# A change to a kernel

A Trainium2 kernel in raw Bass. Each change is traced through the code before it is run; then its result is given, and at the end why.

## The inputs

From the reference program:

~~~python
D_MODEL = 1024
BATCH = 1
SEQ = 1024
DEPTH = 1
D_MIX = D_MODEL
D_ATTN = D_MIX // 2
D_POOL = D_MIX - D_ATTN
HEAD_DIM = 64
N_Q_HEADS = D_ATTN // HEAD_DIM
N_KV_HEADS = 2
Q_PER_KV = N_Q_HEADS // N_KV_HEADS
D_KV = N_KV_HEADS * HEAD_DIM
WINDOW = 128
BLOCK = 128
N_BUCKETS = 32
MAX_DISTANCE = 128
POOL_WINDOWS = (2, 4, 8, 16)
N_POOL_GROUPS = len(POOL_WINDOWS)
POOL_GROUP = D_POOL // N_POOL_GROUPS
D_IN = 2 * D_ATTN + 2 * D_KV + 2 * D_POOL
EPS = 1e-6
NEG = -1e30
CHUNK = 64
N_PREV_CHUNKS = 8
BAND_CHUNKS = N_PREV_CHUNKS + 1
N_HEADS = 16
D_ATTN_2 = N_HEADS * HEAD_DIM
D_CONV = D_MODEL
CONV_WIDTH = 3
MAX_REL = 256
D_FF = 4 * D_MODEL
N_BRANCHES = 2
NEG_INF = -1e30
_drawn_inputs = setup_inputs
def setup_inputs(seed=0):
    out = dict(first_inputs(seed))
    for name, value in second_inputs(seed + 1).items():
        if name != "x":
            out[name + "_2"] = value
    return out
def setup_inputs(seed=0):
    import zlib
    import numpy as np
    out = dict(_drawn_inputs(seed))
    spreads = {}
    factors = {'attn_sink': 8.0,
     'q_norm_g_2': 8.0,
     'k_norm_g_2': 8.0,
     'rel_bias_2': 3.345,
     'conv_b_2': 7.381,
     'b_gate_2': 8.0}
    for name, (base, spread) in spreads.items():
        noise = np.random.default_rng([zlib.crc32(name.encode()), seed]).standard_normal(out[name].shape)
        drawn = base * np.exp(spread * noise) if base else spread * noise
        out[name] = __import__('jax').numpy.asarray(drawn.astype(out[name].dtype))
    for name, factor in factors.items():
        out[name] = (out[name] * factor).astype(out[name].dtype)
    return out
~~~

## The kernel

This version passes the check below. Parts that the changes do not touch are left out, as marked.

~~~python
import concourse.bass as bass
from concourse import mybir
from contextlib import ExitStack
import numpy as np
P = 128
T = 1024
NT = T // P
D = 1024
KB = D // P
CW = 256
HD = 64
EPS = 1e-6
# ... lines 13 to 17 left out
AX = mybir.AxisListType
class Chain:
    def __init__(self, eng, sem, base=0):
        self.eng, self.sem, self.base, self.n = eng, sem, base, 0
# ... lines 22 to 32 left out
def program(nc, io, out):
    ctx = ExitStack()
    with ctx:
        def sb(stack, name, shape, dt=F32):
            return stack.enter_context(nc.sbuf_tensor(name, shape, dt))
        def sem(name):
            return ctx.enter_context(nc.semaphore(name))
# ... lines 40 to 50 left out
        a_hi = sb(ctx, "a_hi", [P, KB, T], F32R)
        a_lo = sb(ctx, "a_lo", [P, KB, T], F32R)
        w_raw = sb(ctx, "w_raw", [P, KB, CW])
        w_hi = [sb(ctx, f"w_hi{s}", [P, KB, CW], F32R) for s in range(2)]
        w_lo = [sb(ctx, f"w_lo{s}", [P, KB, CW], F32R) for s in range(2)]
        res = sb(ctx, "res", [P, 8, T])
# ... lines 57 to 59 left out
        ps = ctx.enter_context(nc.psum_tensor("ps", [P, 8, 512], F32))
# ... lines 61 to 95 left out
        def split_weights(pool, first, last, start, used, rolled=True):
# ... lines 97 to 123 left out
        def three_passes(out_of, lhs_hi, lhs_lo, rhs_hi, rhs_lo, outs, first, final):
            last = None
            for n, (lhs, rhs) in enumerate(((lhs_hi, rhs_hi), (lhs_hi, rhs_lo), (lhs_lo, rhs_hi))):
                for o in outs:
                    last = nc.tensor.matmul(out_of(o), lhs, rhs(o), start=first and n == 0, stop=final and n == 2)
            return last
# ... lines 130 to 134 left out
        def fm_unit(pe, n, slot, fb, u, psl):
# ... lines 136 to 138 left out
            for k in range(KB):
                cols = slice(fb * P, (fb + 1) * P)
                last = three_passes(lambda h: ps[:, 2 * psl + h, :], w_hi[slot][:, k, cols], w_lo[slot][:, k, cols],
# ... lines 142 to 150 left out
        def phase_fm(start, count, dst, conv=None):
# ... lines 152 to 155 left out
            with ExitStack() as mem, nc.Block() as block:
                stage = sb(mem, f"stage_fm{start}", [P, 2, T])
# ... lines 158 to 170 left out
                def _(pe):
                    pe_fm(pe, start, count, u0)
                @block.scalar
                def _(act):
# ... lines 175 to 204 left out
                if conv is not None:
                    @block.vector
                    def _(dve):
# ... lines 208 to 227 left out
        def phase_fm_gated(start, row0, add):
# ... lines 229 to 231 left out
            with ExitStack() as mem, nc.Block() as block:
# ... lines 233 to 240 left out
                def _(pe):
                    pe_fm(pe, start, count, u0)
                @block.scalar
                def _(act):
# ... lines 245 to 255 left out
                def _(dve):
                    with dve.Fori(0, count // 2) as i:
                        for q in range(4):
# ... lines 259 to 261 left out
                            dst = res[:, bass.ds(i * 4 + q, 1), :].rearrange("p a n -> p (a n)")
# ... lines 263 to 274 left out
        def tm_unit(t, bank, col, slot, b_hi, b_lo, ks):
            for k in ks:
                last = three_passes(lambda h: ps[:, bank, col:col + CW], b_hi[:, k, t * P:(t + 1) * P],
# ... lines 278 to 280 left out
        def tm_chunk(pe, n, slot, c, b_hi, b_lo, late=None):
# ... lines 282 to 295 left out
        def phase_tm(start, count, dst, col0, finish=None):
# ... lines 297 to 301 left out
            with ExitStack() as mem, nc.Block() as block:
                stage = sb(mem, f"stage_tm{start}", [P, 2, NT, CW])
# ... lines 304 to 311 left out
                def _(pe):
# ... lines 313 to 317 left out
                def _(dve):
# ... lines 319 to 327 left out
                def _(act):
# ... lines 329 to 342 left out
        with ExitStack() as mem, nc.Block() as block:
# ... lines 344 to 351 left out
            def _(sp):
                load_weights(sp, 0, 2)
            @block.gpsimd
            def _(pool):
# ... lines 356 to 364 left out
            def _(act):
# ... lines 366 to 372 left out
            def _(pe):
# ... lines 374 to 376 left out
            def _(dve):
# ... lines 378 to 394 left out
        def phase_norm(name, x_src, gain, out_start=None, post_gain=None, x_dst=None, next_start=None, next_dst=None,
# ... lines 396 to 402 left out
            first = 0 if leads else 1
            steps = NT + 8
            with ExitStack() as mem, nc.Block() as block:
# ... lines 406 to 410 left out
                stage = sb(mem, f"stage_{name}", [P, NT, 2 * CW]) if follows else None
# ... lines 412 to 418 left out
                def _(sp):
# ... lines 420 to 431 left out
                if count:
                    @block.gpsimd
                    def _(pool):
# ... lines 435 to 439 left out
                def _(act):
# ... lines 441 to 448 left out
                    def x_stats(t):
# ... lines 450 to 453 left out
                        if x_dst is not None:
                            act.dma_start(x_dst[t * P:(t + 1) * P, :], res[:, t, :]).then_inc(n_stored.sem, 16)
                        stats(res[:, t, :], t, norms - 1)
                    for s in range(first, steps + 1):
# ... lines 458 to 463 left out
                        if 0 <= t < NT:
                            act.wait_ge(*n_turned.at(t + 1))
                            nc.scalar.activation(a_hi[:, :, t * P:(t + 1) * P], both(t), ACT.Copy).then_inc(n_hi.sem, 1)
                        t = s - 9
                        if follows and 0 <= t < NT:
                            act.wait_ge(*n_pair.at(2 * t + 2))
                            nc.scalar.activation(stage[:, t, :], ps[:, 4 + t % 4, :], ACT.Copy).then_inc(n_pair_out.sem, 1)
                            act.wait_ge(*n_pair_out.at(t + 1))
                            act.dma_start(next_dst[t * P:(t + 1) * P, 0:2 * CW], stage[:, t, :]).then_inc(n_stored.sem, 16)
# ... lines 473 to 476 left out
                def _(dve):
# ... lines 478 to 491 left out
                    def unit_out(c, t):
                        dve.wait_ge(mm_tm, (c0 + c) * 8 + t + 1)
                        bank = t if c < 3 else 4 + t % 4
                        if post:
                            ins = nc.vector.tensor_copy(mt[:, t, c * CW:(c + 1) * CW], ps[:, bank, 0:CW])
                        else:
                            cols = res[:, t, c * CW:(c + 1) * CW]
                            ins = nc.vector.tensor_tensor(cols, ps[:, bank, 0:CW], cols, ALU.add)
                        ins.then_inc(ev_tm, 1)
# ... lines 501 to 507 left out
                    for s in range(first, steps):
# ... lines 509 to 514 left out
                        if post and 0 <= t < NT:
# ... lines 516 to 519 left out
                            nc.vector.tensor_tensor(res[:, t, :], res[:, t, :], mt[:, t, :], ALU.add).then_inc(n_added.sem, 1)
                        t = s - 2
                        if 0 <= t < NT:
# ... lines 523 to 527 left out
                            nc.vector.scalar_tensor_tensor(mt[:, t, :], res[:, t, :], r, g_pre[:, :],
                                                           ALU.mult, ALU.mult).then_inc(n_normed.sem, 1)
                        t = s - lag - 1
                        if 0 <= t < NT:
                            dve.wait_ge(*n_hi.at(t + 1))
                            nc.vector.tensor_tensor(a_lo[:, :, t * P:(t + 1) * P], both(t),
                                                    a_hi[:, :, t * P:(t + 1) * P].bitcast(F32), ALU.subtract).then_inc(n_lo.sem, 1)
                    chained[0] = link.n
                @block.tensor
                def _(pe):
# ... lines 538 to 541 left out
                    for s in range(first, steps):
                        if leads and s < NT:
                            before = 2 * 8 + 4 + s if s < 4 else 3 * 8 + s - 4
                            pe.wait_ge(ev_tm, 8 + c0 * 8 + before + 1)
                            tm_unit(s, 4 + s % 4, 0, (out_start + 3) % 2, a_hi, a_lo, range(KB)).then_inc(mm_tm, 1)
                        t = s - 8
                        if follows and 0 <= t < NT:
# ... lines 549 to 555 left out
                            for q in range(2):
                                tm_unit(t, 4 + t % 4, q * CW, (next_start + q) % 2, a_hi, a_lo, range(KB)).then_inc(n_pair.sem, 1)
                        t = s - lag
                        if 0 <= t < NT:
# ... lines 560 to 562 left out
                            for f in range(KB):
                                last = nc.tensor.transpose(ps[:, 2 * (t % 2) + f // 4, (f % 4) * P:(f % 4 + 1) * P],
                                                           mt[:, t, f * P:(f + 1) * P], ident[:, :])
                            last.then_inc(n_turned.sem, 1)
# ... lines 567 to 572 left out
        def phase_attention(name, pairs, src, q_col, k_col, v_col, grouped, back, fwd, ext, norm_gains, sinks,
# ... lines 574 to 576 left out
            STEPS = 16
            normed = norm_gains is not None
            S_BANK, PT_BANK, O_BANK, G_BANK, T_BANK = 0, 2, 4, 5, 7
            heads = 2 * pairs
            with ExitStack() as mem, nc.Block() as block:
                qk_raw = sb(mem, f"qk_raw_{name}", [P, NT, 2, HD])
# ... lines 583 to 586 left out
                v_st = sb(mem, f"v_st_{name}", [P, 2, NT, P], F32R)
                bias = sb(mem, f"bias_{name}", [P, 2, wmax])
                prob = sb(mem, f"prob_{name}", [P, 2, wmax])
                pt_hi = sb(mem, f"pt_hi_{name}", [P, nslot, 256], F32R)
                pt_lo = sb(mem, f"pt_lo_{name}", [P, nslot, 256], F32R)
                o_tmp = sb(mem, f"o_tmp_{name}", [HD, 256])
                square = sb(mem, f"square_{name}", [P, 512])
                stage = sb(mem, f"stage_{name}", [P, 2, 512])
                st = sb(mem, f"st_{name}", [P, 2, 7])
                hst = sb(mem, f"hst_{name}", [P, 6, 16])
                gains = sb(mem, f"gains_{name}", [P, 1])
                sink_t = sb(mem, f"sink_{name}", [P, 8])
                def S(n):
                    return sem(f"{n}_{name}")
                const_in, const_ok = S("const_in"), S("const_ok")
                head_in = S("head_in")
# ... lines 603 to 609 stand in the diff
                valued, o_half, o_done = S("valued"), S("o_half"), S("o_done")
                mm_h, ev_h = S("mm_h"), S("ev_h")
                st_h = [S("st_h0"), S("st_h1")]
                src_v = src.rearrange("(t p) n -> p t n", p=P)
                feed(block, w_start, 2 * w_pairs, lambda j: (mm_h, j * 4 + 4))
                if grouped:
                    bias_parts = [(0, P, 0, wmax)]
                else:
                    bias_parts = [(0, HD, 0, wmax - HD), (HD, P, HD, wmax)]
                n_const = 2 if normed else 1
# ... lines 620 to 629 stand in the diff
                    return ps[:, S_BANK:S_BANK + 2, 0:320] if nk == 5 else ps[:, S_BANK, 0:nk * P]
                def tile_view(tile, slot, c0, nk):
                    v = tile[:, slot, c0:c0 + nk * P]
                    return v.rearrange("p (a n) -> p a n", a=2) if nk == 5 else v
                def pt_groups(m):
                    k0, k1 = window(m % 8)
                    sl = k0 - (2 * ((m % 8) // 2) - back)
                    cols = slice((m % 2) * P, (m % 2 + 1) * P)
                    groups = [(sl, min(4, k1 - k0), PT_BANK, cols)]
                    if k1 - k0 > 4:
                        groups.append((sl + 4, k1 - k0 - 4, PT_BANK + 1, cols))
                    return groups
                @block.tensor
                def _(pe):
                    def scores(i, n, head_slot):
                        b = n % 8
                        k0, k1 = window(b)
                        pe.wait_ge(shifted, i * STEPS + (n + 1))
                        for kk in (k_hi, k_lo):
                            for bank, c0, c1 in pieces(k1 - k0):
                                last = nc.tensor.matmul(ps[:, S_BANK + bank, 0:c1 - c0],
                                                        q_st[:, head_slot, b * P:(b + 1) * P],
                                                        kk[:, head_slot, k0 * P + c0:k0 * P + c1],
                                                        start=kk is k_hi, stop=kk is k_lo)
                        last.then_inc(scored, 1)
                    def turn(i, m):
                        k0, k1 = window(m % 8)
                        pe.wait_ge(scaled, i * STEPS + (m + 1))
                        pe.wait_ge(lo_p, i * STEPS + (m + 1))
                        for j in range(k1 - k0):
                            last = nc.tensor.transpose(ps[:, PT_BANK + j // 4, (j % 4) * P:(j % 4 + 1) * P],
# ... lines 661 to 667 stand in the diff
                        for kb in range(first, last_kb + 1):
                            sl = kb - (2 * g - back)
                            for pt in (pt_hi, pt_lo):
                                last = nc.tensor.matmul(ps[:, O_BANK, 0:256], v_st[:, h, kb, :], pt[:, sl, :],
                                                        start=(kb == first and pt is pt_hi),
                                                        stop=(kb == last_kb and pt is pt_lo))
                        last.then_inc(valued, 1)
                    def round_(head, r):
                        if r == 0:
                            if normed:
                                pe.wait_ge(raw_ok, head + 1)
                            else:
                                pe.wait_ge(head_in, (head + 1) * 48)
                        pe.wait_ge(lo_r, head * 2 + (r + 1))
                        for t in range(4):
# ... lines 683 to 721 stand in the diff
                def _(act):
                    def load_head(head, k_off):
                        for raw, col in ((qk_raw[:, :, 0, :], head * HD + q_col), (qk_raw[:, :, 1, :], k_off + k_col),
                                         (v_raw[:, :, :], k_off + v_col)):
                            act.dma_start(raw, src_v[:, :, bass.ds(col, HD)]).then_inc(head_in, 16)
                    def load_bias(head, slot):
                        for p0, p1, c0, c1 in bias_parts:
                            act.dma_start(bias[p0:p1, slot, c0:c1],
                                          bass.AP(ext.tensor, head * (P * 768) + (p0 * 767 + 127 + c0),
                                                  [[767, p1 - p0], [1, c1 - c0]])).then_inc(bias_in[slot], 16)
                    def kv_of(i, plus):
# ... lines 733 to 735 left out
                    def root(head):
                        if normed:
                            act.wait_ge(sq_done, head + 1)
                            nc.scalar.activation(hst[:, 1, :], hst[:, 0, :], ACT.Sqrt, scale=1.0 / HD,
                                                 bias=eps_t[:, :]).then_inc(root_done, 1)
                    def round_hi(head, slot, r):
                        act.wait_ge(turned_r, head * 2 + (r + 1))
                        cols = slice(r * 512, (r + 1) * 512)
                        nc.scalar.activation(q_st[0:HD, slot, cols], ps[0:HD, T_BANK, :], ACT.Copy,
                                             scale=gains[0:HD, 0:1])
                        for side in (1, 0):
                            last = nc.scalar.activation(k_hi[side * HD:(side + 1) * HD, slot, cols],
                                                        ps[HD:P, T_BANK, :], ACT.Copy, scale=gains[HD:P, 0:1])
                        last.then_inc(hi_r, 1)
                    def v_high(head, slot):
                        act.wait_ge(head_in, (head + 1) * 48)
                        nc.scalar.activation(v_st[:, slot, :, 0:HD], v_raw[:, :, :], ACT.Copy).then_inc(hi_v, 1)
                    if normed:
                        for j in range(2):
                            act.dma_start(gains[j * HD:(j + 1) * HD, :], norm_gains[j].rearrange("(d o) -> d o", o=1)).then_inc(const_in, 16)
                    else:
                        act.dma_start(sink_t[:, :], sinks.partition_broadcast(P)).then_inc(const_in, 16)
                    load_head(0, 0)
                    load_bias(0, 0)
                    act.wait_ge(const_ok, 1)
                    root(0)
# ... lines 762 to 782 stand in the diff
                                s = n % 2
                                act.wait_ge(shifted, i * STEPS + (n + 2))
                                nc.scalar.activation(prob[:, s, 0:w], prob[:, s, 0:w], ACT.Exp,
                                                     bias=st[:, s, 1:2], accum_out=st[:, s, 2:3]).then_inc(exped, 1)
# ... lines 787 to 819 stand in the diff
                        act.wait_ge(st_h[s], 16 * (4 * w_pairs + 1))
                @block.vector
                def _(dve):
                    for s_, n_ in ((shifted, 1), (lo_p, 1), (o_done, 1), (valued, 1), (lo_r, 1), (ev_h, 2),
                                   (st_h[0], 16), (st_h[1], 16)):
                        dve.sem_inc(s_, n_)
                    for pt in (pt_hi, pt_lo):
                        nc.vector.memset(pt[:, nslot - 1, 0:P].bitcast(F32), 0.0)
                        nc.vector.memset(pt[:, 0, P:256].bitcast(F32), 0.0)
                    if not grouped:
                        nc.vector.memset(bias[0:HD, :, wmax - HD:wmax], NEG)
                        nc.vector.memset(bias[HD:P, :, 0:HD], NEG)
                    dve.wait_ge(const_in, 16 * n_const)
                    if normed:
                        nc.vector.tensor_scalar(gains[0:HD, :], gains[0:HD, :], 0.125, None, ALU.mult).then_inc(const_ok, 1)
                    else:
                        nc.vector.memset(gains[HD:P, :], 1.0)
                        nc.vector.memset(gains[0:HD, :], 0.125).then_inc(const_ok, 1)
# ... lines 838 to 856 stand in the diff
                        link(nc.vector.tensor_scalar(hst[:, 3, :], hst[:, 0, :], 1.0 / HD, EPS, ALU.mult, ALU.add))
                        link(nc.vector.tensor_tensor(hst[:, 4, :], hst[:, 2, :], hst[:, 2, :], ALU.mult))
                        link(nc.vector.tensor_tensor(hst[:, 4, :], hst[:, 4, :], hst[:, 3, :], ALU.mult))
                        link(nc.vector.tensor_scalar(hst[:, 4, :], hst[:, 4, :], -0.5, 1.5, ALU.mult, ALU.add))
                        link(nc.vector.tensor_tensor(hst[:, 5, :], hst[:, 4, :], hst[:, 2, :], ALU.mult))
                        rows = qk_raw[:, :, :, :].rearrange("p t j d -> p (t j) d")
                        nc.vector.tensor_tensor(rows, rows, hst[:, 5, :].unsqueeze(2).to_broadcast([P, 2 * NT, HD]),
                                                ALU.mult).then_inc(raw_ok, 1)
                    def round_lo(head, slot, r):
                        dve.wait_ge(hi_r, head * 2 + (r + 1))
                        cols = slice(r * 512, (r + 1) * 512)
                        nc.vector.scalar_tensor_tensor(q_st[HD:P, slot, cols], ps[0:HD, T_BANK, :], gains[0:HD, 0:1],
                                                       q_st[0:HD, slot, cols].bitcast(F32), ALU.mult, ALU.subtract)
                        for side in range(2):
                            ins = nc.vector.scalar_tensor_tensor(k_lo[side * HD:(side + 1) * HD, slot, cols],
                                                                 ps[HD:P, T_BANK, :], gains[HD:P, 0:1],
                                                                 k_hi[HD:P, slot, cols].bitcast(F32),
                                                                 ALU.mult, ALU.subtract)
                        ins.then_inc(lo_r, 1)
# ... lines 876 to 903 stand in the diff
                                link(nc.vector.tensor_tensor_reduce(out=tile_view(prob, s, 0, nk), in0=score_view(nk),
                                                                    in1=tile_view(bias, hh, off, nk), scale=1.0,
                                                                    scalar=-3.0e38, op0=ALU.add, op1=ALU.max,
                                                                    accum_out=st[:, s, 0:1]))
                                if not normed:
# ... lines 909 to 932 stand in the diff
                                else:
                                    dve.wait_ge(exped, i * (2 * STEPS) + (2 * n + 2))
                                    total = st[:, s, 5:6]
                                    link(nc.vector.tensor_tensor(total, st[:, s, 2:3], st[:, s, 4:5], ALU.add))
# ... lines 937 to 953 stand in the diff
        def phase_mix1():
            windows = (2, 4, 8, 16)
            with ExitStack() as mem, nc.Block() as block:
                gin = sb(mem, "mix_gate", [P, 2, T])
                uin = sb(mem, "mix_u", [P, 2, T])
                pad = sb(mem, "mix_pad", [P, 2, T + 16])
                y_hi = sb(mem, "mix_y_hi", [P, T], F32R)
                y_lo = sb(mem, "mix_y_lo", [P, T], F32R)
                y = sb(mem, "mix_y", [P, T])
                inv = sb(mem, "mix_inv", [P, 4, 16])
# ... lines 964 to 976 left out
                def _(sp):
# ... lines 978 to 991 left out
                def _(pe):
                    pe.wait_ge(pw_ok, 1)
                    for g in range(4):
# ... lines 995 to 998 left out
                        last = three_passes(lambda h: ps[:, b + h, :], pw_hi[:, g, :], pw_lo[:, g, :],
                                            lambda h: y_hi[:, h * 512:(h + 1) * 512],
                                            lambda h: y_lo[:, h * 512:(h + 1) * 512], (0, 1), True, True)
                        last.then_inc(pooled, 1)
                @block.scalar
                def _(act):
                    act.wait_ge(par, 48)
                    nc.scalar.activation(pw_hi[:, :, :], pw[:, :, :], ACT.Copy).then_inc(pw_h, 1)
                    for j in range(8):
                        if j >= 4:
# ... lines 1009 to 1011 left out
                            nc.scalar.activation(y_hi[:, :], y[:, :], ACT.Copy).then_inc(yh, 1)
# ... lines 1013 to 1020 left out
                        nc.scalar.activation(a_hi[:, j, :], res[:, j, :], ACT.Copy).then_inc(hi, 1)
                @block.vector
                def _(dve):
# ... lines 1024 to 1029 left out
                    nc.vector.tensor_tensor(pw_lo[:, :, :], pw[:, :, :], pw_hi[:, :, :].bitcast(F32),
                                            ALU.subtract).then_inc(pw_ok, 1)
                    for j in range(8):
                        if j >= 4:
# ... lines 1034 to 1056 left out
                            nc.vector.tensor_tensor(y[:, :], y[:, :], u, ALU.subtract).then_inc(ydone, 1)
# ... lines 1058 to 1062 left out
                            nc.vector.tensor_tensor(y_lo[:, :], y[:, :], y_hi[:, :].bitcast(F32), ALU.subtract).then_inc(yl, 1)
                            dve.wait_ge(scaled, g + 1)
                        dve.wait_ge(silued, j + 1)
                        nc.vector.tensor_tensor(res[:, j, :], res[:, j, :], gin[:, j % 2, :], ALU.mult).then_inc(prod, 1)
                        dve.wait_ge(hi, j + 1)
                        nc.vector.tensor_tensor(a_lo[:, j, :], res[:, j, :], a_hi[:, j, :].bitcast(F32),
                                                ALU.subtract).then_inc(lo, 1)
        def phase_split(name, src=None):
            with ExitStack() as mem, nc.Block() as block:
                if src is not None:
                    tile = sb(mem, f"split_in_{name}", [P, 2, T])
                    @block.sync
                    def _(sp):
# ... lines 1076 to 1082 left out
                def _(act):
                    for j in range(KB):
                        if src is not None:
                            act.wait_ge(*row_in[j % 2].at(16 * (j // 2 + 1)))
                        nc.scalar.activation(a_hi[:, j, :], row(j), ACT.Copy).then_inc(n_hi.sem, 1)
                @block.vector
                def _(dve):
                    for j in range(KB):
                        dve.wait_ge(*n_hi.at(j + 1))
                        nc.vector.tensor_tensor(a_lo[:, j, :], row(j), a_hi[:, j, :].bitcast(F32),
                                                ALU.subtract).then_inc(n_lo.sem, 1)
# ... lines 1094 to 1097 left out
        def phase_mlp():
            start = W_MLP[0][0]
            u0, c0 = fm_units[0], tm_chunks[0]
            with ExitStack() as mem, nc.Block() as block:
# ... lines 1102 to 1107 left out
                def _(sp):
                    load_weights(sp, start + 2, N_CHUNKS)
                    for t in range(NT):
                        sp.wait_ge(ev_tm, 8 + c0 * 8 + 15 * 8 + t + 1)
                        sp.dma_start(out[0, t * P:(t + 1) * P, :], res[:, t, :]).then_inc(o_st, 16)
                    sp.wait_ge(o_st, 16 * NT)
                @block.gpsimd
                def _(pool):
                    def one(i, n, last=False):
# ... lines 1117 to 1125 left out
                        nc.gpsimd.tensor_tensor(w_hi[slot][:, :, :], w_raw[:, :, :],
                                                zero[:, 0:1].unsqueeze(2).to_broadcast([P, KB, CW]),
                                                ALU.add).then_inc(hi_done, 1)
# ... lines 1129 to 1137 left out
                def _(pe):
# ... lines 1139 to 1150 left out
                def _(act):
# ... lines 1152 to 1160 left out
                def _(dve):
                    with dve.Fori(0, 4) as i:
# ... lines 1163 to 1168 left out
                        for c in range(4):
                            for t in range(NT):
                                dve.wait_ge(mm_tm, i * 32 + (c0 * 8 + c * 8 + t + 1))
                                dst = res[:, t, c * CW:(c + 1) * CW]
# ... lines 1173 to 1241 left out
~~~

## The check

Each version is built for the chip and then run in the instruction-level simulator with its race detector on. The run must end, and the outputs must be finite and agree with the reference within bounds. A version can fail by a data race, a semaphore race, a deadlock, NaN or inf, wrong values, a read of memory that it has not written, or a refusal by the build. The simulator fills memory that was never written with NaN and refuses most reads of bytes that still belong to an earlier tile.

## Change 1, to the kernel above

~~~diff
--- before.py
+++ after.py
@@ -603,7 +603,7 @@
                 bias_in = [S("bias_in0"), S("bias_in1")]
                 sq_done, root_done, raw_ok = S("sq_done"), S("root_done"), S("raw_ok")
                 turned_r, hi_r, lo_r = S("turned_r"), S("hi_r"), S("lo_r")
-                hi_v, head_ok = S("hi_v"), S("head_ok")
+                hi_v = S("hi_v")
                 dve_self = S("dve_self")
                 scored, shifted, exped, scaled = S("scored"), S("shifted"), S("exped"), S("scaled")
                 turned, hi_p, lo_p = S("turned"), S("hi_p"), S("lo_p")
@@ -620,10 +620,12 @@
                 def window(b):
                     return max(0, b - back), min(NT, b + fwd + 1)
                 def pair_loop(eng, body):
-                    with eng.Fori(0, min(pairs - 1, w_pairs)) as i:
-                        body(i, False, True)
-                    for n in range(min(pairs - 1, w_pairs), pairs):
-                        body(n, n == pairs - 1, n < w_pairs)
+                    body(0, True, pairs == 1, w_pairs > 0, False)
+                    looped = min(pairs - 1, w_pairs) - 1
+                    with eng.Fori(0, looped) as j:
+                        body(j + 1, False, False, True, True)
+                    for n in range(looped + 1, pairs):
+                        body(n, False, n == pairs - 1, n < w_pairs, n - 1 < w_pairs)
                 def pieces(nk):
                     return [(0, 0, nk * P)] if nk < 5 else [(0, 0, 320), (1, 320, 640)]
                 def score_view(nk):
@@ -661,7 +663,7 @@
                                                        prob[:, m % 2, j * P:(j + 1) * P], ident[:, :])
                         last.then_inc(turned, 1)
                     def values(i, m):
-                        h, g = m // 8, (m % 8) // 2
+                        h, g = m % STEPS // 8, (m % 8) // 2
                         pe.wait_ge(lo_p, i * STEPS + (m + 2))
                         pe.wait_ge(o_done, i * 8 + (m // 2 + 1))
                         first, last_kb = window(2 * g)[0], window(2 * g + 1)[1] - 1
@@ -683,39 +685,42 @@
                             last = nc.tensor.transpose(ps[:, T_BANK, t * P:(t + 1) * P],
                                                        qk_raw[:, 4 * r + t, :, :].rearrange("p j d -> p (j d)"), ident[:, :])
                         last.then_inc(turned_r, 1)
-                    def product_part(i, n):
+                    def product_part(i, n, h):
                         x = n // 2
                         slot, fb, half = (w_start + x // 4) % 2, (x // 2) % 2, x % 2
-                        if n % 2 == 0:
+                        if n % 2 == 0 and h == 0:
                             if x % 4 == 0:
                                 pe.wait_ge(split_done, i * 2 + (w_start + x // 4 + 1))
                             pe.wait_ge(ev_h, i * 8 + (x + 1))
-                        for k in range(4 * (n % 2), 4 * (n % 2) + 4):
+                        k0 = 4 * (n % 2) + 2 * h
+                        for k in range(k0, k0 + 2):
                             cols = slice(fb * P, (fb + 1) * P)
-                            last = three_passes(lambda h: ps[:, G_BANK + x % 2, :], w_hi[slot][:, k, cols],
+                            last = three_passes(lambda _: ps[:, G_BANK + x % 2, :], w_hi[slot][:, k, cols],
                                                 w_lo[slot][:, k, cols],
-                                                lambda h: a_hi[:, k, half * 512:(half + 1) * 512],
-                                                lambda h: a_lo[:, k, half * 512:(half + 1) * 512],
+                                                lambda _: a_hi[:, k, half * 512:(half + 1) * 512],
+                                                lambda _: a_lo[:, k, half * 512:(half + 1) * 512],
                                                 (0,), k == 0, k == KB - 1)
-                        if n % 2:
+                        if n % 2 and h:
                             last.then_inc(mm_h, 1)
                     for r in range(2):
                         round_(0, r)
-                    def body(i, last, gemm):
-                        pe.wait_ge(head_ok, i * 2 + 1)
-                        scores(i, 0, 0)
-                        for n in range(STEPS + 1):
-                            if n >= 1:
+                    pe.wait_ge(lo_r, 3)
+                    scores(0, 0, 0)
+                    def body(i, first, last, gemm, gemm_before):
+                        for n in range(STEPS + 2 if last else STEPS):
+                            if gemm and n < STEPS:
+                                product_part(i, n, 0)
+                            if n % 2 and not (first and n < 2):
+                                values(i, n - 2)
+                            if n <= STEPS and not (first and n < 1):
                                 turn(i, n - 1)
                             if gemm and n < STEPS:
-                                product_part(i, n)
-                            if n >= 2 and n % 2 == 0:
-                                values(i, n - 1)
-                            if n + 1 < STEPS:
-                                if n == 7:
-                                    pe.wait_ge(head_ok, i * 2 + 2)
-                                scores(i, n + 1, (n + 1) // 8)
-                            if n % 8 in (2, 4) and not (last and n >= 8):
+                                product_part(i, n, 1)
+                            if n + 1 < STEPS or (n + 1 == STEPS and not last):
+                                if n % 8 == 7:
+                                    pe.wait_ge(lo_r, i * 4 + (2 * (n // 8) + 5))
+                                scores(i, n + 1, (n + 1) // 8 % 2)
+                            if n % 8 in (3, 5) and not (last and n >= 8):
                                 round_(i * 2 + (n // 8 + 1), n % 8 // 2 - 1)
                     pair_loop(pe, body)
                 @block.scalar
@@ -762,21 +767,13 @@
                     for r in range(2):
                         round_hi(0, 0, r)
                     v_high(0, 0)
-                    act.wait_ge(head_ok, 1)
+                    act.wait_ge(lo_r, 3)
                     load_head(1, kv_of(0, 1))
-                    def body(i, last, gemm):
-                        for n in range(STEPS + 2):
+                    def body(i, first, last, gemm, gemm_before):
+                        for n in range(STEPS + 2 if last else STEPS):
                             hh, nn = n // 8, n % 8
                             prepare = n < STEPS and not (last and n >= 8)
-                            if 1 <= n <= STEPS:
-                                m = n - 1
-                                act.wait_ge(turned, i * STEPS + (m + 1))
-                                act.wait_ge(valued, i * 8 + (m // 2 + 1))
-                                for sl, cnt, bank, cols in pt_groups(m):
-                                    ins = nc.scalar.activation(pt_hi[:, sl:sl + cnt, cols],
-                                                               ps[:, bank, 0:cnt * P].rearrange("p (j n) -> p j n", n=P),
-                                                               ACT.Copy)
-                                ins.then_inc(hi_p, 1)
+                            evacuate = gemm_before if n < 2 else gemm
                             if n < STEPS:
                                 k0, k1 = window(nn)
                                 w = (k1 - k0) * P
@@ -787,33 +784,43 @@
                                 if not normed:
                                     nc.scalar.activation(st[:, s, 4:5], sink_t[:, bass.ds(i * 2 + hh, 1)], ACT.Exp,
                                                          bias=st[:, s, 1:2]).then_inc(exped, 1)
-                            if n >= 3 and n % 2 == 1:
+                            if evacuate and n % 2 == 0:
+                                x = n // 2 - 1
+                                act.wait_ge(mm_h, i * 8 + (x + 1))
+                                act.wait_ge(st_h[x % 2], (i * 4 + (x // 2 + 1)) * 16)
+                                nc.scalar.activation(stage[:, x % 2, :], ps[:, G_BANK + x % 2, :], ACT.Copy).then_inc(ev_h, 1)
+                            if evacuate and n % 2:
+                                x = (n - 1) // 2 - 1
+                                act.wait_ge(ev_h, i * 8 + (x + 3))
+                                act.dma_start(dst[bass.ds(i * (4 * P) + (x // 2) * P, P), (x % 2) * 512:(x % 2 + 1) * 512],
+                                              stage[:, x % 2, :]).then_inc(st_h[x % 2], 16)
+                            if n <= STEPS and not (first and n < 1):
+                                m = n - 1
+                                act.wait_ge(turned, i * STEPS + (m + 1))
+                                act.wait_ge(valued, i * 8 + (m // 2 + 1))
+                                for sl, cnt, bank, cols in pt_groups(m):
+                                    ins = nc.scalar.activation(pt_hi[:, sl:sl + cnt, cols],
+                                                               ps[:, bank, 0:cnt * P].rearrange("p (j n) -> p j n", n=P),
+                                                               ACT.Copy)
+                                ins.then_inc(hi_p, 1)
+                            if n % 2 and not (first and n < 2):
                                 m = n - 2
                                 act.wait_ge(valued, i * 8 + (m // 2 + 2))
                                 act.wait_ge(o_done, i * 8 + (m // 2 + 1))
                                 nc.scalar.activation(o_tmp[:, :], ps[HD:P, O_BANK, 0:256], ACT.Copy).then_inc(o_half, 1)
-                            if gemm and n >= 2 and n % 2 == 0:
-                                x = n // 2 - 1
-                                act.wait_ge(mm_h, i * 8 + (x + 1))
-                                act.wait_ge(st_h[x % 2], (i * 4 + (x // 2 + 1)) * 16)
-                                nc.scalar.activation(stage[:, x % 2, :], ps[:, G_BANK + x % 2, :], ACT.Copy).then_inc(ev_h, 1)
-                            if gemm and n >= 3 and n % 2 == 1:
-                                x = (n - 1) // 2 - 1
-                                act.wait_ge(ev_h, i * 8 + (x + 3))
-                                act.dma_start(dst[bass.ds(i * (4 * P) + (x // 2) * P, P), (x % 2) * 512:(x % 2 + 1) * 512],
-                                              stage[:, x % 2, :]).then_inc(st_h[x % 2], 16)
                             if prepare:
                                 head, slot = i * 2 + (hh + 1), (hh + 1) % 2
                                 if nn == 0:
-                                    root(head)
                                     act.wait_ge(shifted, i * STEPS + (8 * hh + 1))
                                     load_bias(head, slot)
                                 if nn == 2:
+                                    root(head)
+                                if nn == 3:
                                     v_high(head, slot)
-                                if nn in (3, 5):
-                                    round_hi(head, slot, (nn - 3) // 2)
+                                if nn in (4, 6):
+                                    round_hi(head, slot, nn // 2 - 2)
                                 if nn == 7 and not last:
-                                    act.wait_ge(head_ok, i * 2 + (hh + 2))
+                                    act.wait_ge(lo_r, i * 4 + (2 * hh + 5))
                                     load_head(i * 2 + (hh + 2), kv_of(i, hh + 2))
                     pair_loop(act, body)
                     for s in range(2):
@@ -838,19 +845,19 @@
                     dve.wait_ge(const_ok, 1)
                     def flat(t):
                         return t.rearrange("p t j n -> p (t j n)")
-                    def squares(head, link):
-                        dve.wait_ge(head_in, (head + 1) * 48)
-                        for j in range(2):
-                            rows = flat(qk_raw[:, 4 * j:4 * j + 4, :, :])
-                            link(nc.vector.tensor_tensor(square[:, :], rows, rows, ALU.mult))
-                            ins = nc.vector.tensor_reduce(hst[:, 0, 8 * j:8 * j + 8],
-                                                          square[:, :].rearrange("p (g d) -> p g d", d=HD),
-                                                          axis=AX.X, op=ALU.add)
-                            if j == 0:
-                                link(ins)
-                            else:
-                                ins.then_inc(sq_done, 1)
-                                dve.wait_ge(sq_done, head + 1)
+                    def squares(head, j, link):
+                        if j == 0:
+                            dve.wait_ge(head_in, (head + 1) * 48)
+                        rows = flat(qk_raw[:, 4 * j:4 * j + 4, :, :])
+                        link(nc.vector.tensor_tensor(square[:, :], rows, rows, ALU.mult))
+                        ins = nc.vector.tensor_reduce(hst[:, 0, 8 * j:8 * j + 8],
+                                                      square[:, :].rearrange("p (g d) -> p g d", d=HD),
+                                                      axis=AX.X, op=ALU.add)
+                        if j == 0:
+                            link(ins)
+                        else:
+                            ins.then_inc(sq_done, 1)
+                            dve.wait_ge(sq_done, head + 1)
                     def norm(head, link):
                         dve.wait_ge(root_done, head + 1)
                         link(nc.vector.reciprocal(hst[:, 2, :], hst[:, 1, :]))
@@ -876,28 +883,30 @@
                     def v_low(head, slot):
                         dve.wait_ge(hi_v, head + 1)
                         nc.vector.tensor_tensor(v_st[:, slot, :, HD:P], v_raw[:, :, :],
-                                                v_st[:, slot, :, 0:HD].bitcast(F32), ALU.subtract).then_inc(head_ok, 1)
+                                                v_st[:, slot, :, 0:HD].bitcast(F32), ALU.subtract)
                     link = Chain(dve, dve_self)
                     if normed:
-                        squares(0, link)
+                        squares(0, 0, link)
+                        squares(0, 1, link)
                         norm(0, link)
+                    v_low(0, 0)
                     for r in range(2):
                         round_lo(0, 0, r)
-                    v_low(0, 0)
                     done0 = link.n
                     PER = 2 * done0 + STEPS * (2 if normed else 4)
-                    def body(i, last, gemm):
+                    def body(i, first, last, gemm, gemm_before):
                         link = Chain(dve, dve_self, i * PER + done0)
-                        for n in range(STEPS + 2):
+                        for n in range(STEPS + 2 if last else STEPS):
                             hh, nn = n // 8, n % 8
                             if n < STEPS:
                                 k0, k1 = window(nn)
                                 nk = k1 - k0
+                                w = nk * P
                                 s = n % 2
                                 off = (k0 - (nn - back)) * P
                                 if nn == 0:
                                     dve.wait_ge(bias_in[hh], (i + 1) * (16 * len(bias_parts)))
-                                if n >= 2:
+                                if not (first and n < 2):
                                     dve.wait_ge(turned, i * STEPS + (n - 1))
                                 dve.wait_ge(scored, i * STEPS + (n + 1))
                                 nc.vector.memset(st[:, s, 6:7], 0.0)
@@ -909,24 +918,6 @@
                                     link(nc.vector.tensor_tensor(st[:, s, 0:1], st[:, s, 0:1],
                                                                  sink_t[:, bass.ds(i * 2 + hh, 1)], ALU.max))
                                 nc.vector.tensor_scalar(st[:, s, 1:2], st[:, s, 0:1], -1.0, None, ALU.mult).then_inc(shifted, 1)
-                            head, slot = i * 2 + (hh + 1), (hh + 1) % 2
-                            prepare = n < STEPS and not (last and n >= 8)
-                            if prepare and nn in (4, 6):
-                                round_lo(head, slot, nn // 2 - 2)
-                                if nn == 6:
-                                    v_low(head, slot)
-                            if 1 <= n <= STEPS:
-                                m = n - 1
-                                dve.wait_ge(hi_p, i * STEPS + (m + 1))
-                                for sl, cnt, bank, cols in pt_groups(m):
-                                    ins = nc.vector.tensor_tensor(pt_lo[:, sl:sl + cnt, cols],
-                                                                  ps[:, bank, 0:cnt * P].rearrange("p (j n) -> p j n", n=P),
-                                                                  pt_hi[:, sl:sl + cnt, cols].bitcast(F32), ALU.subtract)
-                                ins.then_inc(lo_p, 1)
-                            if n < STEPS:
-                                s = n % 2
-                                k0, k1 = window(nn)
-                                w = (k1 - k0) * P
                                 total = st[:, s, 2:3]
                                 if normed:
                                     dve.wait_ge(exped, i * STEPS + (n + 1))
@@ -937,17 +928,32 @@
                                 link(nc.vector.reciprocal(st[:, s, 3:4], total))
                                 nc.vector.tensor_scalar(prob[:, s, 0:w], prob[:, s, 0:w], st[:, s, 3:4], None,
                                                         ALU.mult).then_inc(scaled, 1)
-                            if n >= 3 and n % 2 == 1:
+                            if n <= STEPS and not (first and n < 1):
+                                m = n - 1
+                                dve.wait_ge(hi_p, i * STEPS + (m + 1))
+                                for sl, cnt, bank, cols in pt_groups(m):
+                                    ins = nc.vector.tensor_tensor(pt_lo[:, sl:sl + cnt, cols],
+                                                                  ps[:, bank, 0:cnt * P].rearrange("p (j n) -> p j n", n=P),
+                                                                  pt_hi[:, sl:sl + cnt, cols].bitcast(F32), ALU.subtract)
+                                ins.then_inc(lo_p, 1)
+                            if n % 2 and not (first and n < 2):
                                 m = n - 2
-                                h, g = m // 8, (m % 8) // 2
+                                h, g = m % STEPS // 8, (m % 8) // 2
                                 dve.wait_ge(o_half, i * 8 + (m // 2 + 1))
-                                out_rows = res[h * HD:(h + 1) * HD, bass.ds(i, 1), g * 256:(g + 1) * 256]
+                                pair = i + (m // STEPS)
+                                out_rows = res[h * HD:(h + 1) * HD, bass.ds(pair, 1), g * 256:(g + 1) * 256]
                                 nc.vector.tensor_tensor(out_rows.rearrange("p a n -> p (a n)"), ps[0:HD, O_BANK, 0:256],
                                                         o_tmp[:, :], ALU.add).then_inc(o_done, 1)
-                            if prepare and normed and nn == 0:
-                                squares(head, link)
-                            if prepare and normed and nn == 1:
-                                norm(head, link)
+                            if n < STEPS and not (last and n >= 8):
+                                head, slot = i * 2 + (hh + 1), (hh + 1) % 2
+                                if normed and nn < 2:
+                                    squares(head, nn, link)
+                                if normed and nn == 2:
+                                    norm(head, link)
+                                if nn == 4:
+                                    v_low(head, slot)
+                                if nn in (4, 6):
+                                    round_lo(head, slot, nn // 2 - 2)
                         if not last:
                             link.close(PER)
                     pair_loop(dve, body)
~~~

### Trace

1. The hunks, in order.
   - Semaphores: `head_ok` is dropped; `hi_v` stays.
   - `pair_loop`: body 0 is peeled, the loop passes `j + 1`, and the body takes `first` and `gemm_before`.
   - `values`: `h` becomes `m % STEPS // 8`.
   - `product_part`: split into halves `h` of two `k` each (G banks 5, 6; `mm_h`, `ev_h`).
   - PE body: 16 steps (18 in the last), tail of the previous pair carried over, waits on `lo_r` in place of `head_ok`.
   - ACT prologue and body: `lo_r` waits; exp first, then evacuation, then `pt_hi`, then `o_tmp`; preparation moved.
   - DVE: `squares` takes `j`; `v_low` loses its increment and moves before `round_lo`, in the prologue and in the body; `pt_lo` moves after scaling; `res` index uses `pair`.

2. Thresholds of `lo_r`. The DVE list starts it at 1 with `(lo_r, 1)`, and each `round_lo` adds 1. After both rounds of head H it is 2H + 3.
   - Head 0: 3, which is `pe.wait_ge(lo_r, 3)`.
   - n = 7 in pair i: head 2i+1, so 4i+5; the code gives `i * 4 + (0 + 5)`.
   - n = 15: head 2i+2, so 4i+7; the code gives 4i+2+5.
   The constants agree.

3. Does `lo_r` still cover `v_low`, which no longer increments? In the DVE order `v_low` stands before the rounds, so the increment of round 1 comes from a later instruction of the same queue. The Trainium skill's PSUM page calls the VectorE queue strict FIFO. The `round_lo` stores without their own increment were covered by a later one in the same way. PE `values` for head 2i+1 first runs at n = 11, after the n = 7 wait. The cover holds once `lo_r` gets that far.

4. Can it get that far in the prologue? Each engine's order for head 0 is as follows.
   - PE: `for r in range(2): round_(0, r)`, then `pe.wait_ge(lo_r, 3)`.
   - ACT: `root(0)`, then `for r in range(2): round_hi(0, 0, r)`, then `v_high(0, 0)`, then `act.wait_ge(lo_r, 3)`.
   - DVE: `squares`, `norm` if normed, then `v_low(0, 0)`, then `for r in range(2): round_lo(0, 0, r)`.

   By hand, with `lo_r` = 1:
   - `round_(0, 0)` waits `lo_r` >= 1 and passes; `turned_r` = 1.
   - `round_hi(0, 0, 0)` waits `turned_r` >= 1 and passes; `hi_r` = 1.
   - `round_(0, 1)` waits `lo_r` >= `0 * 2 + (1 + 1)` = 2. It needs `round_lo(0, 0, 0)`.
   - DVE stands at `v_low(0, 0)`: `dve.wait_ge(hi_v, head + 1)`, so `hi_v` >= 1.
   - `hi_v` is raised only in `v_high`, by `.then_inc(hi_v, 1)`. ACT reaches it after `round_hi(0, 0, 1)`.
   - `round_hi(0, 0, 1)` waits `turned_r` >= `0 * 2 + (1 + 1)` = 2, which `round_(0, 1)` raises.

   The cycle is PE on `lo_r` = 2, DVE on `hi_v` = 1, ACT on `turned_r` = 2, and back to PE.

5. Can anything open the cycle? The start list raises `shifted`, `lo_p`, `o_done`, `valued`, `lo_r`, `ev_h` and `st_h`; `hi_v`, `turned_r` and `hi_r` are absent. `lo_r` starts at 1, one short of 2. Before the change DVE ran `round_lo` for r = 0 and 1 first, which released PE and ACT, and `v_low` came after; ACT then reached `v_high`. The move of `v_low(0, 0)` alone closes the ring. An engine's stream waits in order, so DVE cannot pass `v_low`. Both forms, normed or not, contain it: the three waits of the cycle do not depend on `normed`.

6. Does the body have the same ring? ACT runs `v_high` at nn = 3 and `round_hi` at nn = 4 and 6; DVE runs `v_low` at nn = 4 and `round_lo` at 4 and 6. There `hi_v` arrives before round 0 is needed. The moved order suits the body and not the prologue.

7. Remaining places, briefly: the carried tail.
   - `values(i, -1)` at n = 1: h = 15 // 8 = 1, g = 3, `lo_p` >= 16i+1, `o_done` >= 8i. For i = 1, `lo_p` after 16 halves is 17 and `o_done` after seven evacuations is 8. Consistent.
   - `pt_hi` for m = 0 waits `valued` >= 8i+1, met by `values(i, -1)`, which PE issues ahead of `turn(i, 0)`.
   - Evacuation at n = 0 has x = -1, stage slot 1, `st_h[1]` >= 64i, `mm_h` >= 8i. The store at n = 1 goes to rows 512i - 128, which are rows 384 to 511 of the pair before, and waits `ev_h` >= 8i+2.
   - `res` takes `pair = i + (m // STEPS)` = i - 1 for m = -1. Correct.

8. Other resources. `prob` slot reuse waits `turned` >= 16i + n - 1, the transpose of n - 2. `bias` slots reload after `shifted` 16i+1 or 16i+9, once the previous eight blocks have read them. `product_part` covers k = 0..7 over two n and two h, with `start` at k = 0 and `stop` at k = 7. The link count per pair is unchanged. `w_pairs` and `kv_of` stand in lines left out, so the count `looped` and the head offset cannot be checked; neither matters to the prologue.

9. Weighing. The ring of step 4 is certain on every schedule and lies ahead of the first score of the first attention phase, so no body step runs. Nothing met earlier in the changed lines is a race or an illegal operand. The expected outcome is that three engines wait on one another for ever in the prologue.

Verdict before the run: it deadlocks (chance of passing: 2 in 100).

### Result

The version deadlocked.

~~~text
DeadlockException: Deadlock detected!
simulate(): machine quiescent with 26 timeline(s) still parked — deadlock:
  core 0 I-1163: parked on SemWait { wait: SyncWait { sync_type: semaphore, id: 155, ant_name: Some("mm_h_a1"), wait_mode: sem_ge_reg, wait_value: None, wait_reg: Some("Pool_tmp_1160") }, receive_overhead_ns: 35 }
  core 0 I-1197: parked on SemWait { wait: SyncWait { sync_type: semaphore, id: 142, ant_name: Some("lo_r_a1"), wait_mode: sem_ge_imm, wait_value: Some(2), wait_reg: None }, receive_overhead_ns: 29 }
  core 0 I-15282: parked on SemWait { wait: SyncWait { sync_type: semaphore, id: 102, ant_name: Some("split_done"), wait_mode: sem_ge_reg, wait_value: None, wait_reg: Some("SP_tmp_1122") }, receive_overhead_ns: 0 }
  core 0 I-2364: parked on SemWait { wait: SyncWait { sync_type: semaphore, id: 140, ant_name: Some("turned_r_a1"), wait_mode: sem_ge_imm, wait_value: Some(2), wait_reg: None }, receive_overhead_ns: 8 }
[cut]
~~~

## Trying a fix

Step 4 found this fault: the message parks one timeline on `lo_r_a1` at 2 and another on `turned_r_a1` at 2; its cut part presumably holds DVE on `hi_v`. The repair must raise `hi_v` before `round_hi(0, 0, 1)`, yet keep `v_low` covered by `lo_r`.

~~~diff
--- before.py
+++ after.py
@@ -765,7 +765,7 @@
                     act.wait_ge(const_ok, 1)
                     root(0)
+                    v_high(0, 0)
                     for r in range(2):
                         round_hi(0, 0, r)
-                    v_high(0, 0)
                     act.wait_ge(lo_r, 3)
                     load_head(1, kv_of(0, 1))
~~~

`v_high(0, 0)` needs only `head_in` at 48, so `hi_v` becomes 1 without a transpose. DVE then passes `v_low(0, 0)` and runs both `round_lo` calls, which release PE and ACT. The order matches the body's, and `lo_r` at 3 still covers `v_low` before `load_head(1, ...)` refills `v_raw`. No count or space changes. The remaining risk is a second fault in the carried tail or in left-out lines, now reached for the first time; the printed thresholds look consistent. Chance of passing: 88 in 100.

The patched version passed the check.

The run confirms that the prologue no longer hangs and shows no fault in the carried tail; the patched version was not run on a chip. The patch cures the fault, and the V copy now stands ahead of head 0's `round_hi` calls on ACT. "The repair must raise `hi_v` before `round_hi(0, 0, 1)`" is false: `v_low(0, 0)` between the two `round_lo` calls would also open the ring and stay covered by `lo_r` at 3.

## Why change 1 failed

The rule is that an engine's stream waits in order, so a wait whose increment lies behind that same engine's later work can never be met; it follows from the `wait_ge` lines themselves. In the earlier passing kernel DVE ran both `round_lo(0, 0, r)` before `v_low(0, 0)`, so ACT could reach `v_high`.

A chip would hang too (not run): the Trainium skill's page on debugging hangs names an unsatisfiable set of semaphore waits as a cause of kernel hangs.

The trace in hindsight. Steps 4 and 5 decided it and hold: step 4 names the ring, and step 5 rightly blames the move of `v_low(0, 0)`. Step 6 already held the model for the repair, since the body raises `hi_v` before round 0. Step 8 left `w_pairs` and `kv_of` open because their lines are left out. The repair touches only the prologue order, so the carried tail, the `lo_r` thresholds and the uncounted `v_low` of steps 2, 3, 7 and 8 stand unchanged in the patched version, which passed the simulator. The trace named no second fault.

To carry over. When a wait or an increment is moved within one engine's stream, trace the prologue and the steady loop separately: walk each engine's waits in order, in the prologue with the starting semaphore values, since an order that suits the loop can close a cycle before it.
